# Reordering the memory key/value projection around the sample-token SSD: key-transpose copies, weight splits, spill DMAs and state transposes on four queues

A Trainium2 kernel in raw Bass, reviewed for correctness before it was run.

## The reference

~~~python
import math
import jax, jax.numpy as jnp
from jax import lax
import numpy as np
D_MODEL = 1024
BATCH = 1
SEQ = 1024
DEPTH = 1
DEC_BATCH = 8
DEC_SEQ = 4
PAST_LEN = 8192
PAGE_SIZE = 128
D_MIX = D_MODEL
D_POOL = D_MIX // 4
POOL_WINDOWS = (2, 4, 8, 16)
N_POOL_GROUPS = len(POOL_WINDOWS)
POOL_GW = D_POOL // N_POOL_GROUPS
POOL_BUF = max(POOL_WINDOWS) - 1
D_SSM = D_MIX - D_POOL
SSM_HEADDIM = 64
SSM_HEADS = D_SSM // SSM_HEADDIM
SSM_GROUPS = 2
SSM_HPG = SSM_HEADS // SSM_GROUPS
SSM_STATE = 128
CONV_W = 4
CONV_DIM = D_SSM + 2 * SSM_GROUPS * SSM_STATE
CHUNK = 128
D_IN = D_POOL + D_SSM + CONV_DIM + SSM_HEADS
N_MEM = 256
MEM_HEADS = 4
MEM_HD = D_MODEL // MEM_HEADS
D_FF = 2816
EPS = 1e-6
kernel_name = 'hybrid_pool_ssd_macaron_decode_step'
def rmsnorm(x, g):
    xf = x.astype(jnp.float32)
    y = xf * lax.rsqrt(jnp.mean(xf * xf, axis=-1, keepdims=True) + EPS)
    return (y * g.astype(jnp.float32)).astype(x.dtype)
def swiglu(h, w_gate, w_up, w_down):
    return (jax.nn.silu(h @ w_gate) * (h @ w_up)) @ w_down
def pool_mix(u, buf, start_pos, w_pool, pool_scale):
    b, t, _ = u.shape
    ext = jnp.concatenate([buf, u], axis=1)
    cs = jnp.cumsum(ext.astype(jnp.float32), axis=1)
    cs = jnp.concatenate([jnp.zeros_like(cs[:, :1]), cs], axis=1)
    pos = start_pos + jnp.arange(t)
    means = []
    for g, w in enumerate(POOL_WINDOWS):
        sl = slice(g * POOL_GW, (g + 1) * POOL_GW)
        hi = cs[:, POOL_BUF + 1:POOL_BUF + 1 + t, sl]
        lo = cs[:, POOL_BUF + 1 - w:POOL_BUF + 1 - w + t, sl]
        cnt = jnp.minimum(pos + 1, w).astype(jnp.float32)
        means.append((hi - lo) / cnt[None, :, None])
    mean = jnp.concatenate(means, axis=-1).astype(u.dtype)
    p = (mean - u).reshape(b, t, N_POOL_GROUPS, POOL_GW)
    out = jnp.einsum('btgc,gcd->btgd', p, w_pool).reshape(b, t, D_POOL) * pool_scale
    return out, ext[:, -POOL_BUF:]
def causal_conv(xbc, conv_buf, conv_w, conv_b):
    t = xbc.shape[1]
    ext = jnp.concatenate([conv_buf, xbc], axis=1)
    out = sum(ext[:, k:k + t] * conv_w[k] for k in range(CONV_W)) + conv_b
    return jax.nn.silu(out), ext[:, -(CONV_W - 1):]
def ssd_chunked(x, dt, a, bm, cm, h0, chunk):
    b, t = x.shape[:2]
    nc = t // chunk
    r = lambda z: z.reshape((b, nc, chunk) + z.shape[2:])
    xc, dtc, bc, cc = r(x), r(dt), r(bm), r(cm)
    acs = jnp.cumsum(dtc * a, axis=2)
    seg = acs[:, :, :, None] - acs[:, :, None, :]
    causal = (jnp.arange(chunk)[:, None] >= jnp.arange(chunk)[None, :])[None, None, :, :, None, None]
    decay = jnp.exp(jnp.where(causal, seg, -jnp.inf))
    scores = jnp.einsum('bclgn,bcsgn->bclsg', cc, bc)
    wgt = scores[..., None] * decay * dtc[:, :, None]
    y_diag = jnp.einsum('bclsgk,bcsgkp->bclgkp', wgt, xc)
    decay_end = jnp.exp(acs[:, :, -1:] - acs) * dtc
    states = jnp.einsum('bclgn,bclgk,bclgkp->bcgkpn', bc, decay_end, xc)
    chunk_decay = jnp.exp(acs[:, :, -1])
    def step(h, inp):
        st, dec = inp
        return h * dec[..., None, None] + st, h
    h_last, h_prev = lax.scan(step, h0, (jnp.moveaxis(states, 1, 0), jnp.moveaxis(chunk_decay, 1, 0)))
    h_prev = jnp.moveaxis(h_prev, 0, 1)
    y_off = jnp.einsum('bclgn,bcgkpn,bclgk->bclgkp', cc, h_prev, jnp.exp(acs))
    y = (y_diag + y_off).reshape(b, t, SSM_GROUPS, SSM_HPG, SSM_HEADDIM)
    return y, h_last
def token_mix(h, pool_buf, conv_buf, ssm_h0, start_pos, w_in, conv_w, conv_b, dt_bias, a_log,
              d_skip, ssm_norm, w_pool, pool_scale, w_out):
    b, t, _ = h.shape
    proj = h @ w_in
    u, z, xbc, dt_raw = jnp.split(proj, [D_POOL, D_POOL + D_SSM, D_POOL + D_SSM + CONV_DIM], axis=-1)
    pool_out, new_pool = pool_mix(u, pool_buf, start_pos, w_pool, pool_scale)
    xbc, new_conv = causal_conv(xbc, conv_buf, conv_w, conv_b)
    xs, bm, cm = jnp.split(xbc, [D_SSM, D_SSM + SSM_GROUPS * SSM_STATE], axis=-1)
    xs = xs.reshape(b, t, SSM_GROUPS, SSM_HPG, SSM_HEADDIM)
    bm = bm.reshape(b, t, SSM_GROUPS, SSM_STATE)
    cm = cm.reshape(b, t, SSM_GROUPS, SSM_STATE)
    dt = jax.nn.softplus(dt_raw.astype(jnp.float32) + dt_bias.astype(jnp.float32))
    dt = dt.reshape(b, t, SSM_GROUPS, SSM_HPG)
    a = -jnp.exp(a_log.astype(jnp.float32)).reshape(SSM_GROUPS, SSM_HPG)
    h0 = ssm_h0.astype(jnp.float32).reshape(b, SSM_GROUPS, SSM_HPG, SSM_HEADDIM, SSM_STATE)
    chunk = CHUNK if t % CHUNK == 0 else t
    y, h_last = ssd_chunked(xs, dt, a, bm, cm, h0, chunk)
    y = y + xs * d_skip.reshape(SSM_GROUPS, SSM_HPG, 1)
    y = y.reshape(b, t, D_SSM).astype(h.dtype)
    y = rmsnorm(y * jax.nn.silu(z), ssm_norm)
    out = jnp.concatenate([pool_out, y], axis=-1) @ w_out
    new_ssm = h_last.reshape(b, SSM_HEADS, SSM_HEADDIM, SSM_STATE)
    return out, new_pool, new_conv, new_ssm
def mem_kv(mem, g_mem, w_mem_k, w_mem_v):
    b = mem.shape[0]
    m = rmsnorm(mem, g_mem)
    k = (m @ w_mem_k).reshape(b, N_MEM, MEM_HEADS, MEM_HD)
    v = (m @ w_mem_v).reshape(b, N_MEM, MEM_HEADS, MEM_HD)
    return k, v
def cross_attn(h, k, v, w_xq, w_xo):
    b, t, _ = h.shape
    q = (h @ w_xq).reshape(b, t, MEM_HEADS, MEM_HD)
    s = jnp.einsum('bthd,bmhd->bhtm', q, k).astype(jnp.float32) * (MEM_HD ** -0.5)
    p = jax.nn.softmax(s, axis=-1).astype(v.dtype)
    o = jnp.einsum('bhtm,bmhd->bthd', p, v).reshape(b, t, D_MODEL)
    return o @ w_xo
def layer(x, k_mem, v_mem, pool_buf, conv_buf, ssm_h0, start_pos, lw):
    (g_ffn1, w1_gate, w1_up, w1_down, g_mix, w_in, conv_w, conv_b, dt_bias, a_log, d_skip,
     ssm_norm, w_pool, pool_scale, w_out, g_xq, w_xq, w_xo, g_ffn2, w2_gate, w2_up, w2_down) = lw
    x = x + 0.5 * swiglu(rmsnorm(x, g_ffn1), w1_gate, w1_up, w1_down)
    mix, new_pool, new_conv, new_ssm = token_mix(rmsnorm(x, g_mix), pool_buf, conv_buf, ssm_h0, start_pos,
                                                 w_in, conv_w, conv_b, dt_bias, a_log, d_skip, ssm_norm,
                                                 w_pool, pool_scale, w_out)
    x = x + mix
    x = x + cross_attn(rmsnorm(x, g_xq), k_mem, v_mem, w_xq, w_xo)
    x = x + 0.5 * swiglu(rmsnorm(x, g_ffn2), w2_gate, w2_up, w2_down)
    return x, new_pool, new_conv, new_ssm
def setup_inputs(seed: int = 0) -> dict:
    key = jax.random.key(seed)
    keys = iter(jax.random.split(key, 48))
    f32 = jnp.float32
    L = DEPTH
    def nrm(shape, scale):
        return jax.random.normal(next(keys), shape, f32) * scale
    def gain(shape):
        return 1.0 + 0.05 * jax.random.normal(next(keys), shape, f32)
    d = {}
    d['x_prompt'] = nrm((BATCH, SEQ, D_MODEL), 1.0)
    d['x_sample'] = nrm((DEC_BATCH, DEC_SEQ, D_MODEL), 1.0)
    d['mem_prompt'] = nrm((BATCH, N_MEM, D_MODEL), 1.0)
    d['cache_mem_k'] = nrm((L, DEC_BATCH, N_MEM, MEM_HEADS, MEM_HD), 1.0)
    d['cache_mem_v'] = nrm((L, DEC_BATCH, N_MEM, MEM_HEADS, MEM_HD), 1.0)
    d['state_pool'] = nrm((L, DEC_BATCH, POOL_BUF, D_POOL), 1.0)
    d['state_conv'] = nrm((L, DEC_BATCH, CONV_W - 1, CONV_DIM), 1.0)
    d['state_ssm'] = nrm((L, DEC_BATCH, SSM_HEADS, SSM_HEADDIM, SSM_STATE), 0.5)
    d['g_ffn1'] = gain((L, D_MODEL))
    d['w1_gate'] = nrm((L, D_MODEL, D_FF), D_MODEL ** -0.5)
    d['w1_up'] = nrm((L, D_MODEL, D_FF), D_MODEL ** -0.5)
    d['w1_down'] = nrm((L, D_FF, D_MODEL), D_FF ** -0.5)
    d['g_mix'] = gain((L, D_MODEL))
    d['w_in'] = nrm((L, D_MODEL, D_IN), D_MODEL ** -0.5)
    d['conv_w'] = nrm((L, CONV_W, CONV_DIM), CONV_W ** -0.5)
    d['conv_b'] = nrm((L, CONV_DIM), 0.02)
    dt0 = jnp.exp(jax.random.uniform(next(keys), (L, SSM_HEADS), f32, math.log(1e-3), math.log(1e-1)))
    d['dt_bias'] = dt0 + jnp.log(-jnp.expm1(-dt0))
    d['a_log'] = jnp.log(jax.random.uniform(next(keys), (L, SSM_HEADS), f32, 1.0, 16.0))
    d['d_skip'] = gain((L, SSM_HEADS))
    d['ssm_norm'] = gain((L, D_SSM))
    d['w_pool'] = nrm((L, N_POOL_GROUPS, POOL_GW, POOL_GW), POOL_GW ** -0.5)
    d['pool_scale'] = 0.5 + 0.1 * jax.random.normal(next(keys), (L, D_POOL), f32)
    d['w_out'] = nrm((L, D_MIX, D_MODEL), D_MIX ** -0.5)
    d['g_mem'] = gain((L, D_MODEL))
    d['w_mem_k'] = nrm((L, D_MODEL, D_MODEL), D_MODEL ** -0.5)
    d['w_mem_v'] = nrm((L, D_MODEL, D_MODEL), D_MODEL ** -0.5)
    d['g_xq'] = gain((L, D_MODEL))
    d['w_xq'] = nrm((L, D_MODEL, D_MODEL), D_MODEL ** -0.5)
    d['w_xo'] = nrm((L, D_MODEL, D_MODEL), D_MODEL ** -0.5)
    d['g_ffn2'] = gain((L, D_MODEL))
    d['w2_gate'] = nrm((L, D_MODEL, D_FF), D_MODEL ** -0.5)
    d['w2_up'] = nrm((L, D_MODEL, D_FF), D_MODEL ** -0.5)
    d['w2_down'] = nrm((L, D_FF, D_MODEL), D_FF ** -0.5)
    d['g_final'] = gain((D_MODEL,))
    return d
def reference(x_prompt, x_sample, mem_prompt, cache_mem_k, cache_mem_v, state_pool, state_conv, state_ssm,
              g_ffn1, w1_gate, w1_up, w1_down, g_mix, w_in, conv_w, conv_b, dt_bias, a_log, d_skip,
              ssm_norm, w_pool, pool_scale, w_out, g_mem, w_mem_k, w_mem_v, g_xq, w_xq, w_xo,
              g_ffn2, w2_gate, w2_up, w2_down, g_final):
    bp = x_prompt.shape[0]
    hp, hs = x_prompt, x_sample
    mk_p, mv_p, pool_p, conv_p, ssm_p = [], [], [], [], []
    pool_s, conv_s, ssm_s = [], [], []
    for l in range(DEPTH):
        lw = (g_ffn1[l], w1_gate[l], w1_up[l], w1_down[l], g_mix[l], w_in[l], conv_w[l], conv_b[l],
              dt_bias[l], a_log[l], d_skip[l], ssm_norm[l], w_pool[l], pool_scale[l], w_out[l],
              g_xq[l], w_xq[l], w_xo[l], g_ffn2[l], w2_gate[l], w2_up[l], w2_down[l])
        k_p, v_p = mem_kv(mem_prompt, g_mem[l], w_mem_k[l], w_mem_v[l])
        zero_pool = jnp.zeros((bp, POOL_BUF, D_POOL), x_prompt.dtype)
        zero_conv = jnp.zeros((bp, CONV_W - 1, CONV_DIM), x_prompt.dtype)
        zero_ssm = jnp.zeros((bp, SSM_HEADS, SSM_HEADDIM, SSM_STATE), jnp.float32)
        hp, pb, cb, sb = layer(hp, k_p, v_p, zero_pool, zero_conv, zero_ssm, 0, lw)
        mk_p.append(k_p)
        mv_p.append(v_p)
        pool_p.append(pb)
        conv_p.append(cb)
        ssm_p.append(sb)
        hs, pb2, cb2, sb2 = layer(hs, cache_mem_k[l], cache_mem_v[l], state_pool[l], state_conv[l],
                                  state_ssm[l], PAST_LEN, lw)
        pool_s.append(pb2)
        conv_s.append(cb2)
        ssm_s.append(sb2)
    y_prompt = rmsnorm(hp, g_final)
    y_sample = rmsnorm(hs, g_final)
    return (y_prompt, y_sample, jnp.stack(mk_p), jnp.stack(mv_p), jnp.stack(pool_p), jnp.stack(conv_p),
            jnp.stack(ssm_p), jnp.stack(pool_s), jnp.stack(conv_s), jnp.stack(ssm_s))
_drawn_inputs = setup_inputs
def setup_inputs(seed=0):
    import zlib
    import numpy as np
    out = dict(_drawn_inputs(seed))
    spreads = {}
    factors = {'d_skip': 3.27, 'g_xq': 8.0, 'g_ffn2': 3.847}
    for name, (base, spread) in spreads.items():
        noise = np.random.default_rng([zlib.crc32(name.encode()), seed]).standard_normal(out[name].shape)
        drawn = base * np.exp(spread * noise) if base else spread * noise
        out[name] = __import__('jax').numpy.asarray(drawn.astype(out[name].dtype))
    for name, factor in factors.items():
        out[name] = (out[name] * factor).astype(out[name].dtype)
    return out
~~~

## The kernel before

This version passed the check below.

Parts that the change does not touch are left out, as marked.

~~~python
from contextlib import ExitStack
import concourse.bass as bass
from concourse import mybir
F32 = mybir.dt.float32
F32R = mybir.dt.float32r
I32 = mybir.dt.int32
ALU = mybir.AluOpType
ACT = mybir.ActivationFunctionType
AX = mybir.AxisListType
P = 128
D = 1024
KT = D // P
SEQ = 1024
NB = 8
SL = 4
NS = NB * SL
T = SEQ + NS
TN = T // 3
NT = 3
LASTP = SEQ - 2 * TN
DFF = 2816
FT = DFF // P
CHUNKS = FT // 2
EPS = 1e-6
D_POOL, D_SSM, CONV_DIM, HEADS, HD, ST = 256, 768, 1280, 12, 64, 128
HG = HEADS // 2
CH = SEQ // P
Y_MID = (1, 3, 5)
YT = D_SSM // P
WINDOWS = (2, 4, 8, 16)
PBUF = 15
NMEM, MH, MHD = 256, 4, 256
ATT_SCALE = MHD ** -0.5
NHT = SEQ // P * MH
N_END, DG_END = 9, 45
S_MAX, S_SOFT, S_SCALE, S_BACK, S_VALUES, S_OUT, S_TURN = 17, 18, 19, 21, 22, 30, 31
G1, GMIX, GMEM, GXQ, GF2, GFIN, CW, CB, GSSM, PSC = 0, 8, 16, 24, 32, 40, 48, 88, 98, 104
NPAR = 106
U_F1, U_IN, U_MEM, U_KV, U_OUT, U_XQ, U_XO, U_F2 = 0, 66, 84, 86, 102, 110, 118, 126
U_END = U_F2 + 3 * FT
IN_BLOCKS = list(range(8, 18)) + [0, 1] + list(range(2, 8))
DT_TILES = ((0, 3 * P), (3 * P, 3 * P), (6 * P, T - 6 * P))
NORM_SUBS = ((0, 128), (128, 128), (256, 96))
TURNS = ((0, 0), (1, 0), (0, 1), (1, 1), (0, 2), (1, 2))
# ... lines 45 to 51 left out
def build(nc, A, O):
    ctx = ExitStack()
    with ctx:
# ... lines 55 to 61 left out
        KTB = KT * T * 4
# ... lines 63 to 109 left out
        NPRE = 3 + SEQ + NB * 7
# ... lines 111 to 117 left out
        NUE = PBUF + SEQ + NB * (PBUF + SL)
# ... lines 119 to 176 left out
        NTT = SEQ // P + 1
# ... lines 178 to 208 left out
        bank = [ctx.enter_context(nc.psum_tensor(f"bank{i}", [P, 512], F32)) for i in range(8)]
        x_spill = nc.dram_tensor("x_spill", [P, KT, T], F32).ap()
        kT_spill = nc.dram_tensor("kT_spill", [P, KT, NMEM], F32).ap()
        acs_row = nc.dram_tensor("acs_row", [CH * HEADS, P], F32).ap()
        eacs_row = nc.dram_tensor("eacs_row", [CH * HEADS, P], F32).ap()
        def sem(name):
            return ctx.enter_context(nc.semaphore(name))
# ... lines 216 to 222 left out
        kv_ev, kt_ready, kt_copied = sem("kv_ev"), sem("kt_ready"), sem("kt_copied")
        s_kvout, s_ktout = sem("s_kvout"), sem("s_ktout")
        n_hi, n_lo, n_sq, n_sum, n_st, n_ms, n_rs = (
            sem("n_hi"), sem("n_lo"), sem("n_sq"), sem("n_sum"), sem("n_st"), sem("n_ms"), sem("n_rs"))
# ... lines 227 to 306 left out
        def slot_of(w):
            return 2 + (w - U_KV) % 4 if U_KV <= w < U_OUT else w % 6
        def stat_index(v, n):
            return 3 * (1, 3, 4).index(v) + n
# ... lines 311 to 315 left out
        def wait_slot(eng, w, i):
            if isinstance(i, int):
                w, i = w + 6 * i, 0
                if U_KV <= w < U_OUT:
                    j = w - U_KV
                    if j < 4:
                        eng.wait_ge(p_ready, (48, 54)[j // 2])
# ... lines 323 to 349 left out
        def _(eng):
# ... lines 351 to 435 left out
                unit(U_IN + k, wv["w_in"][:, :, IN_BLOCKS[k] * P:(IN_BLOCKS[k] + 1) * P])
                if k % 2 and k < 17:
                    tail_out(k - 7)
                    tail_out(k - 6)
            mp = A["mem_prompt"].rearrange("a (t p) d -> p (a t) d", p=P)
            for t in range(2):
                unit(U_MEM + t, mp[:, t:t + 1, :])
            tail_out(10)
            tail_out(11)
            def kv_unit(j):
                half, k = j // 4 % 2, j % 4 * 2
                unit(U_KV + j, wv[("w_mem_k", "w_mem_v")[j // 8]][:, k:k + 2, 512 * half:512 * half + 512])
            def kv_out(hv):
                eng.wait_ge(kv_ev, 2 * hv + 2)
                out = O[("mem_k_prompt", "mem_v_prompt")[hv // 2]].rearrange("l a (t p) h d -> p (l a t) (h d)", p=P)
                eng.dma_start(out[:, :, 512 * (hv % 2):512 * (hv % 2) + 512], kst[:, :, :]).then_inc(s_kvout, 16)
            def kt_out(h):
                for p_ in range(2):
                    eng.wait_ge(kt_copied, 2 * h + p_ + 1)
                    eng.dma_start(kT_spill[:, 4 * h + 2 * p_:4 * h + 2 * p_ + 2, :], kts[p_][:, :, :]).then_inc(s_ktout, 16)
            def dec_load(q_):
                eng.dma_start(dec[(q_ - 1) % 3][:, :, :].rearrange("p h l -> p (h l)"),
                              acs_row.rearrange("r l -> (r l)")[HEADS * P * (q_ - 1):HEADS * P * q_].partition_broadcast(P))\
                   .then_inc(s_x[(q_ - 1) % 3], 16)
            def cea_load(q_):
                eng.dma_start(cea[q_ % 2][:, :, :].rearrange("p h l -> p (h l)"),
                              eacs_row.rearrange("r l -> (r l)")[P * HEADS * (q_ - 1):P * HEADS * q_].partition_broadcast(P))\
                   .then_inc(s_x[3], 16)
            def h0_load(b):
                if b >= 4:
                    eng.wait_ge(s_h0[b % 4], 16)
                eng.dma_start(h0[:, b, :, :], h0_in[:, YT * b:YT * b + YT, :]).then_inc(s_h0[b % 4], 16)
            for j in range(4):
                kv_unit(j)
            eng.wait_ge(p_ready, 54)
            for j in range(4, 12):
                kv_unit(j)
                h0_load(j - 4)
                if j == 8:
                    eng.wait_ge(acs_c, 1)
                    eng.dma_start(acs_row[:, :], acsT[:, :]).then_inc(s_x[4], 16)
                    eng.dma_start(eacs_row[:, :], eacsT[:, :]).then_inc(s_x[4], 16)
                if j == 7:
                    kv_out(0)
                    kt_out(0)
            kv_unit(12)
            kv_out(1)
            kt_out(1)
            for j in (13, 14, 15):
                kv_unit(j)
            kv_out(2)
            for k in range(2):
                unit(U_OUT + k, wv["w_out"][:, :, k * P:(k + 1) * P])
            eng.wait_ge(s_h0n, YT)
            eng.dma_start(h0_out[:, 0:4 * YT, :], h0[:, 0:4, :, :].rearrange("p b j n -> p (b j) n")).then_inc(s_h0[0], 16)
            eng.wait_ge(s_x[4], 48)
            eng.wait_ge(yo_ready, NB)
            eng.wait_ge(s_ktout, 64)
            dec_load(1)
            dec_load(2)
            kv_out(3)
            for j in range(YT):
                eng.wait_ge(s_h0n, YT + j + 1)
                eng.dma_start(h0_out.rearrange("p (b j) n -> p b j n", j=YT)[:, 4:8, j, :], h0[:, 4:8, j, :])\
                   .then_inc(s_h0o, 16)
                if j == 1:
                    eng.wait_ge(s_h0[0], 48)
                    dec_load(3)
            cea_load(2)
            for k in (2, 3):
                unit(U_OUT + k, wv["w_out"][:, :, k * P:(k + 1) * P])
            for q_ in range(2, CH):
                eng.wait_ge(yd_ready, q_)
                eng.wait_ge(c_ready, 2 * (q_ - 1))
                cea_load(q_ + 1)
                if q_ + 2 <= CH:
                    dec_load(q_ + 2)
                if q_ == 6:
                    for k in (4, 5):
                        unit(U_OUT + k, wv["w_out"][:, :, k * P:(k + 1) * P])
            for n in range(2):
                eng.wait_ge(c_sum, (4, 7)[n])
                eng.dma_start(x[:, 0:YT, cols(n)], x_spill[:, 0:YT, cols(n)]).then_inc(s_back[n], 16)
            eng.wait_ge(s_hoc, 1)
            eng.dma_start(O["ssm_prompt"].rearrange("l a (j e) d n -> (e d) (l a j) n", e=2), hout[:, :, :])\
# ... lines 521 to 536 left out
            eng.wait_ge(n_sq, 6)
            eng.wait_ge(s_ktout, 64)
            eng.wait_ge(s_kvout, 64)
            eng.dma_start(kT[:, :, :], kT_spill).then_inc(s_kv2, 16)
# ... lines 541 to 577 left out
            eng.wait_ge(s_kvout, 64)
            eng.wait_ge(s_ktout, 64)
            eng.wait_ge(s_dd, 16)
            eng.wait_ge(s_h0o, 16 * YT)
# ... lines 582 to 688 left out
        def _(eng):
            c = [0]
            def hi_unit(u0, j, i):
                w = u0 + j
                if isinstance(i, int) and w + 6 * i >= U_END:
# ... lines 694 to 697 left out
            def hi_pair(w):
                hi_unit(w, 0, 0)
                hi_unit(w, 1, 0)
            def link(ins):
                c[0] += 1
# ... lines 703 to 710 left out
            def x_evac(t):
                M = P if t < 8 else NS
# ... lines 713 to 715 left out
            def r_square(t):
                M = P if t < 8 else NS
# ... lines 718 to 729 left out
            def ffn(u0, f, i):
                for t in range(6):
                    ffn_turn(f, i, t)
                    if t == 0:
                        hi_unit(u0, 4, i)
                        hi_unit(u0, 5, i)
                    if t >= 4:
                        hi_unit(u0, 2 * t - 2, i)
                        hi_unit(u0, 2 * t - 1, i)
            def ffn_last_split(u0, f, v, base_, g):
                i = CHUNKS - 1
# ... lines 741 to 745 left out
                for t in range(4):
                    ffn_turn(f, i, t)
                    if t == 0:
                        hi_unit(u0, 4, i)
                        hi_unit(u0, 5, i)
                split(0)
                ffn_turn(f, i, 4)
                hi_unit(u0, 6, i)
                hi_unit(u0, 7, i)
                ffn_turn(f, i, 5)
                hi_unit(u0, 8, i)
                hi_unit(u0, 9, i)
                split(1)
                split(2)
            def ffn_last_rows(u0, f, base_):
                i = CHUNKS - 1
                for t in range(4):
                    ffn_turn(f, i, t)
                    if t == 0:
                        hi_unit(u0, 4, i)
                        hi_unit(u0, 5, i)
                for n in range(2):
                    eng.wait_ge(f_x, base_ - 24 + 8 * (n + 1))
# ... lines 769 to 787 left out
            eng.wait_ge(tr_act, 3)
            hi_unit(U_F1, 0, 0)
            for k in range(4):
                norm_hi(0, k, x, G1)
            hi_unit(U_F1, 1, 0)
            eng.wait_ge(tr_dve, 3)
            for k in range(4, KT):
                norm_hi(0, k, x, G1)
            x_evac(3)
            r_square(0)
            hi_unit(U_F1, 2, 0)
            r_square(1)
            hi_unit(U_F1, 3, 0)
            r_square(2)
            x_evac(4)
# ... lines 803 to 811 left out
            r_square(5)
            hi_unit(U_F1, 4, 0)
            hi_unit(U_F1, 5, 0)
            x_evac(7)
            ffn_turn(0, 0, 1)
# ... lines 817 to 829 left out
            for t in (4, 5):
                ffn_turn(0, 0, t)
                hi_unit(U_F1, 2 * t - 2, 0)
                hi_unit(U_F1, 2 * t - 1, 0)
            with eng.Fori(1, CHUNKS - 1) as i:
                ffn(U_F1, 0, i)
# ... lines 836 to 857 left out
            for pair in range(9):
# ... lines 859 to 875 left out
                for n in range(NT):
# ... lines 877 to 880 left out
                    if (pair, n) == (8, 1):
                        hi_pair(U_KV)
                    if pair >= 6:
                        for mm in range(2):
# ... lines 885 to 893 left out
            def kv_evict(hv):
# ... lines 895 to 897 left out
                    eng.wait_ge(kt_ready, 2 * hv)
                wait(eng, s_kvout, 16 * hv)
                for t in range(2):
                    eng.activation(kst[:, t, :], bank[6 + t][:, :], ACT.Copy, scale=nrm[:, 1, t:t + 1]).then_inc(kv_ev, 1)
            hi_unit(U_KV, 2, 0)
            eng.wait_ge(s_dexp, 1)
            link(eng.activation(ser[2][:, :, :], ser[1][:, :, :], ACT.Exp, scale=-1.0))
            eng.sem_inc(s_dexp, 1)
            link(eng.activation(expa[:, :, :], alog[:, :, :], ACT.Exp))
            eng.sem_inc(s_dexp, 1)
            hi_unit(U_KV, 3, 0)
            hi_unit(U_KV, 4, 0)
            kv_evict(0)
            eng.wait_ge(s_dec, 1)
            np_ = 8 * HEADS
            B7 = bank[3]
            fl = lambda t: t[:, :, :].rearrange("p c h -> p (c h)")
            link(eng.activation(acsT[:, :], bank[4][0:np_, 0:P], ACT.Copy))
            link(eng.activation(eacsT[:, :], acsT[:, :], ACT.Exp))
            eng.sem_inc(acs_c, 1)
            link(eng.activation(fl(dedt)[:, 0:np_], B7[:, np_:2 * np_], ACT.Exp))
            link(eng.activation(fl(cd)[:, 0:np_], B7[:, 2 * np_:3 * np_], ACT.Exp))
            link(eng.activation(fl(dedt)[0:NS, np_:np_ + HEADS], B7[0:NS, 3 * np_:3 * np_ + HEADS], ACT.Exp))
            link(eng.activation(ea_s[:, :, :].rearrange("p j t -> p (j t)"), bank[5][:, 0:YT * (NS + NB)], ACT.Exp))
            eng.sem_inc(s_dece, 1)
            for j in range(2):
                eng.wait_ge(t1, j + 1)
                eng.activation(xb[:, 512 * j:512 * j + 512], bank[j][0:NS, :], ACT.Copy).then_inc(t1_ev, 1)
            hi_unit(U_KV, 5, 0)
            eng.wait_ge(s_dec, 2)
            eng.activation(acs[:, :, :].rearrange("p c h -> p (c h)"), bank[4][:, P:P + np_], ACT.Copy)\
               .then_inc(acs_c, 1)
            eng.wait_ge(seg_ready, 1)
            eng.activation(ew[:, 0:HEADS * NS], bank[3][0:NS, 0:HEADS * NS], ACT.Exp).then_inc(e_done, 1)
            for j in (6, 7, 8):
                hi_unit(U_KV, j, 0)
            for b in range(NB):
                eng.wait_ge(s_h0t, 2 * b + 1)
                wait(eng, yo_ready, b - 1)
                eng.activation(h0T[:, b % 2, 0:512], bank[(0, 3)[b % 2]][:, :], ACT.Copy).then_inc(s_h0a, 1)
                if b == 0:
                    kv_evict(1)
                if b == 3:
                    kv_evict(2)
                if b < 7:
                    hi_unit(U_KV, 9 + b, 0)
            eng.wait_ge(yo_ready, NB)
            eng.activation(yb[:, :], bank[2][:, 0:3 * HD], ACT.Copy).then_inc(yc_done, 1)
            kv_evict(3)
            hi_pair(U_OUT)
            def decays(q_):
                d_ = dec[(q_ - 1) % 3]
                eng.wait_ge(s_x[(q_ - 1) % 3], 32 + 16 * ((q_ - 1) // 3 + 1))
                for g in range(2):
                    for h in range(HG * g, HG * g + HG):
                        ins = eng.activation(d_[:, h, :], d_[:, h, :], ACT.Relu, bias=acs[:, q_ - 1, h:h + 1], scale=-1.0)
                    link(ins)
                    eng.activation(d_[:, HG * g:HG * g + HG, :], d_[:, HG * g:HG * g + HG, :], ACT.Exp, scale=-1.0).then_inc(e_done, 1)
            def take_b(q_):
                eng.wait_ge(xd_ready, 2 + q_)
                wait(eng, st_ready, q_ - 2)
                if q_ == 2:
                    eng.wait_ge(s_h0st, 2 * YT)
                eng.activation(btok[q_ % 2][:, :, :].rearrange("p g n -> p (g n)"), bank[1][:, 256:512], ACT.Copy).then_inc(t1_ev, 1)
            def y_square(q_):
                M, tok = chunk(q_)[1:]
                eng.wait_ge(y_ev, q_ + 1)
                if q_ == 0:
                    eng.wait_ge(g_done, 1)
                eng.activation(z[:, :, tok], xs[:, :, tok], ACT.Square).then_inc(r_sq, 1)
            eng.wait_ge(s_h0x, 2)
            eng.wait_ge(xd_ready, 2)
            for j in range(YT):
                for e in range(2):
                    half = slice(64 * e, 64 * e + 64)
                    ins = eng.activation(dsk[half, j, :], ident[half, half], ACT.Copy, scale=dskip[half, j:j + 1])
            link(ins)
            take_b(1)
            eng.wait_ge(acs_c, 2)
            decays(1)
            for q_ in range(1, CH + 1):
                if q_ < CH:
                    decays(q_ + 1)
                    take_b(q_ + 1)
                y_square(q_ - 1)
                if q_ in (2, 4):
                    hi_unit(U_OUT, q_ // 2 + 1, 0)
            def pool_hi(n):
                eng.activation(h_hi[:, 0:2, cols(n)], pool_out[:, :, cols(n)], ACT.Copy).then_inc(po_hi, 1)
# ... lines 987 to 1061 left out
            def y_out(t):
                M = P if t < 8 else NS
# ... lines 1064 to 1069 left out
        def _(eng):
# ... lines 1071 to 1083 left out
            def norm_sum(v, n):
# ... lines 1085 to 1087 left out
                eng.tensor_tensor(sq[:, 0, :], sq[:, 0, :], sq[:, 1, :], ALU.add).then_inc(n_sum, 1)
            def w_split(u, i=0):
                w = u + 6 * i
                if isinstance(w, int) and w >= U_END:
# ... lines 1092 to 1095 left out
            def w_pair(w):
                w_split(w)
                w_split(w + 1)
            def norm_rs(v, n):
                w, sl = stat_index(v, n), slice(3 * n, 3 * n + 3)
# ... lines 1101 to 1118 left out
            def x_evac(t):
                M = P if t < 8 else NS
# ... lines 1121 to 1166 left out
            def ffn_head(u0, f, i):
                w_split(u0 + 2, i)
                w_split(u0 + 3, i)
                ffn_gate(f, i, 0)
                ffn_up(f, i, 0)
                ffn_gate(f, i, 1)
                ffn_mid(f, i, 0)
                ffn_up(f, i, 1)
                w_split(u0 + 4, i)
                w_split(u0 + 5, i)
                for t in (2, 3):
                    ffn_gate(f, i, t)
                    ffn_mid(f, i, t - 1)
                    ffn_up(f, i, t)
            def ffn_tail(u0, f, i, low=None):
# ... lines 1182 to 1188 left out
                ffn_up(f, i, 4)
                w_split(u0 + 6, i)
                ffn_gate(f, i, 5)
                ffn_mid(f, i, 4)
                w_split(u0 + 7, i)
                ffn_up(f, i, 5)
                for n in (1, 2):
# ... lines 1196 to 1208 left out
            x_evac(2)
            w_split(U_F1)
            eng.wait_ge(tr_dve, 3)
            for k in range(4):
                norm_lo(0, 0, k, x, G1)
            w_split(U_F1 + 1)
            for k in range(4, KT):
                norm_lo(0, 0, k, x, G1)
            x_evac(3)
            x_evac(4)
            w_split(U_F1 + 2)
            w_split(U_F1 + 3)
            x_stats(0)
            x_evac(5)
# ... lines 1223 to 1228 left out
            ffn_mid(0, 0, 0)
            w_split(U_F1 + 4)
            w_split(U_F1 + 5)
            ffn_up(0, 0, 1)
            x_stats(1)
# ... lines 1234 to 1257 left out
            ffn_up(0, last, 4)
            w_split(U_F1 + 6, last)
            ffn_gate(0, last, 5)
            ffn_mid(0, last, 4)
            w_split(U_F1 + 7, last)
            ffn_up(0, last, 5)
            for m in range(KT):
# ... lines 1265 to 1341 left out
            evict_in(0, 1, 1)
            w_split(U_F1 + 8, last)
            w_split(U_F1 + 9, last)
            norm_rs(1, 2)
            norm_factors(1, 2)
# ... lines 1347 to 1407 left out
            for i in range(2):
# ... lines 1409 to 1413 left out
                L = NUE
# ... lines 1415 to 1456 left out
            for n in range(NT):
# ... lines 1458 to 1461 left out
                if n == 1:
                    w_pair(U_KV)
                    eng.wait_ge(r_sq, 11)
                    link(eng.tensor_scalar(nrm[:, 0, 0:2], nrm[:, 3, 0:2], 1.0 / D, EPS, ALU.mult, ALU.add))
# ... lines 1466 to 1477 left out
            eng.sem_inc(s_dexp, 1)
            w_split(U_KV + 2)
            link(eng.tensor_scalar(mx[:, :, :], raw[:, :, :], 0.0, None, ALU.max))
            eng.wait_ge(s_dexp, 2)
# ... lines 1482 to 1485 left out
            link(eng.tensor_scalar(qq[:, :, :], zz[:, :, :], 1.0 / 17, None, ALU.mult))
            w_split(U_KV + 3)
            for k in (15, 13, 11, 9, 7, 5, 3):
                link(eng.scalar_tensor_tensor(out=qq[:, :, :], in0=qq[:, :, :], scalar=1.0 / k, in1=zz[:, :, :],
# ... lines 1490 to 1498 left out
            eng.sem_inc(s_decd, 1)
            w_split(U_KV + 4)
            eng.wait_ge(s_dece, 1)
            link(eng.tensor_tensor(dedt[0:NS, 8, :], dedt[0:NS, 8, :], dt_[0:NS, 8, :], ALU.mult))
# ... lines 1503 to 1520 left out
                eng.wait_ge(t1, 2 * q_ + 2)
                link(eng.tensor_tensor(xdt[o][:, 8:12, :], bank[1][:, 0:256].rearrange("p (h d) -> p h d", d=HD), by_dt(8, 12),
                                       ALU.mult))
                eng.sem_inc(xd_ready, 1)
            def mask_scores(q_):
                eng.wait_ge(sc_ready, q_ + 1)
                link(eng.tensor_tensor(sm[q_ % 2][:, :, :], bank[2][:, 0:256].rearrange("p (g l) -> p g l", g=2),
                                       bc(upper[:, :].unsqueeze(1), [P, 2, P]), ALU.mult))
                eng.sem_inc(sm_done, 1)
            def weigh(q_):
                for g in range(2):
                    eng.wait_ge(e_done, 2 * q_ + g)
                    e3 = dec[(q_ - 1) % 3][:, g * HG:(g + 1) * HG, :]
                    eng.tensor_tensor(e3, e3, bc(sm[q_ % 2][:, g, :].unsqueeze(1), [P, HG, P]), ALU.mult).then_inc(wg_ready, 1)
            def scale_c(q_):
                eng.wait_ge(s_x[3], 32 + 16 * (q_ - 1))
                for g in range(2):
                    c3 = cea[q_ % 2][:, g * HG:(g + 1) * HG, :]
                    eng.tensor_tensor(c3, c3, bc(bcT[:, 2 + g, (q_ - 1) * P:q_ * P].unsqueeze(1), [P, HG, P]), ALU.mult)\
                       .then_inc(c_ready, 1)
            def gate_chunk(q_):
                tok = chunk(q_)[2]
                a, b = (bank[i] for i in y_pair(q_))
                eng.wait_ge(yd_ready, q_ + 1)
                link(eng.tensor_tensor(xs[:, 0:4, tok], a[:, :].rearrange("p (j l) -> p j l", j=4), z[:, 0:4, tok], ALU.mult))
                link(eng.tensor_tensor(xs[:, 4:6, tok], b[:, 0:256].rearrange("p (j l) -> p j l", j=2), z[:, 4:6, tok], ALU.mult))
                eng.sem_inc(y_ev, 1)
            def update_state(q_):
                tail_ = bank[y_pair(q_ + 1)[1]][:, 256:512]
                eng.wait_ge(st_ready, q_)
                if q_ > 1:
                    eng.wait_ge(hc_ready, q_ - 1)
                    link(eng.tensor_tensor(hT[:, 0:512], hc[:, 0:512], bank[7][:, :], ALU.add))
                    link(eng.tensor_tensor(hT[:, 512:768], hc[:, 512:768], tail_, ALU.add))
                else:
                    link(eng.tensor_copy(hT[:, 0:512], bank[7][:, :]))
                    link(eng.tensor_copy(hT[:, 512:768], tail_))
                eng.sem_inc(h_upd, 1)
            def kt_copy(h):
                for p_ in range(2):
                    eng.wait_ge(kt_ready, 2 * h + p_ + 1)
                    if h:
                        eng.wait_ge(s_ktout, 16 * (p_ + 1))
                    elif p_:
                        for s in range(2):
                            eng.wait_ge(tail_d[s], 16 * (2 * 5 + 9))
                    eng.tensor_copy(kts[p_][:, :, :].rearrange("p a b -> p (a b)"), bank[(2, 4)[p_]][:, :]).then_inc(kt_copied, 1)
            eng.wait_ge(s_mask, 1)
            tri = up_s[:, 0:NS]
            eng.tensor_tensor(ud[:, 0:HEADS * NS].rearrange("p (h l) -> p h l", h=HEADS), bc(tri.unsqueeze(1), [NS, HEADS, NS]),
                              bc(dta[0:NS, 8, :].unsqueeze(2), [NS, HEADS, NS]), ALU.mult).then_inc(ud_ready, 1)
            w_split(U_KV + 5)
            kt_copy(0)
            tok = slice(SEQ, T)
            eng.wait_ge(sc_ready, 1)
            link(eng.tensor_tensor(sm_s[:, 0:2 * NS].rearrange("p (g l) -> p g l", g=2),
                                   bank[0][0:NS, 0:2 * NS].rearrange("p (g l) -> p g l", g=2),
                                   bc(tri.unsqueeze(1), [NS, 2, NS]), ALU.mult))
            eng.sem_inc(sm_done, 1)
            for g in range(2):
                eng.wait_ge(e_done, 1)
                e3 = ew[:, g * HG * NS:(g + 1) * HG * NS].rearrange("p (h l) -> p h l", h=HG)
                eng.tensor_tensor(e3, e3, bc(sm_s[:, g * NS:(g + 1) * NS].unsqueeze(1), [NS, HG, NS]), ALU.mult)\
                   .then_inc(wg_ready, 1)
            w_split(U_KV + 6)
            eng.wait_ge(yd_ready, 1)
            for g in range(2):
                link(eng.tensor_copy(ytok[:, 384 * g:384 * g + 384], y_bank(g)[0:NS, 0:384]))
            eng.sem_inc(yc_done, 1)
            w_pair(U_KV + 7)
            eng.wait_ge(yt_ready, 1)
            for j in range(YT):
                ins = eng.scalar_tensor_tensor(out=xs[:, j, tok], in0=xs[:, j, tok], scalar=dskip[:, j:j + 1],
                                               in1=bank[5][:, NS * j:NS * j + NS], op0=ALU.mult, op1=ALU.add)
            link(ins)
            for g in range(2):
                eng.tensor_tensor(bx[:, g, :, :],
                                  bc(xb[:, D_SSM + P * g:D_SSM + P * g + P].unsqueeze(1), [NS, NB, P]),
                                  bc(up_s[:, NS:NS + NB].unsqueeze(2), [NS, NB, P]), ALU.mult).then_inc(s_h0x, 1)
            def add_state(i):
                half, j = i // YT, i % YT
                bs = slice(4 * half, 4 * half + 4)
                eng.wait_ge(s_h0st, i + 1)
                eng.wait_ge(h0_sc, 4 * half + 4)
                eng.tensor_tensor(h0[:, bs, j, :], h0[:, bs, j, :],
                                  bx_bank(i)[:, :].rearrange("p (b n) -> p b n", b=4), ALU.add).then_inc(s_h0n, 1)
            for b in range(NB):
                eng.wait_ge(s_h0t, 2 * b + 2)
                wait(eng, yo_ready, b - 1)
                eng.tensor_copy(h0T[:, b % 2, 512:768], bank[(1, 4)[b % 2]][:, 0:256]).then_inc(s_h0d, 1)
                if b == 0:
                    kt_copy(1)
                if b > 4:
                    add_state(2 * (b - 5) + 1)
                if b < 7:
                    w_split(U_KV + 9 + b)
                if b >= 4:
                    add_state(2 * (b - 4))
            eng.wait_ge(yt_ready, 2)
            t3 = hT[:, 0:YT * NS].rearrange("p (j t) -> p j t", j=YT)
            for c_, q_, p0, p1, x_ in ((192, 0, 0, P, 0), (320, 1, 0, P, 2), (0, 0, 0, HD, 1), (0, 1, HD, P, 1)):
                ins = eng.tensor_tensor(t3[p0:p1, x_:YT:3, :],
                                        bank[2][p0:p1, c_:c_ + P].rearrange("p (g h t) -> p g h t", g=2, h=2)[:, :, q_, :],
                                        ea_s[p0:p1, x_:YT:3, 0:NS], ALU.mult)
            link(ins)
            link(eng.tensor_tensor(xs[:, :, tok], xs[:, :, tok], t3, ALU.add))
            eng.sem_inc(y_ev, 1)
# ... lines 1628 to 1637 left out
            for q_ in range(1, CH + 1):
# ... lines 1639 to 1646 left out
                if q_ in (2, 4):
                    w_split(U_OUT + q_ // 2 + 1)
            def pool_low(n):
                eng.wait_ge(po_hi, 7 + n)
# ... lines 1651 to 1860 left out
            ffn_up(1, 0, 1)
            w_split(U_F2 + 4)
            w_split(U_F2 + 5)
            norm_factors(4, 1)
            ffn_gate(1, 0, 2)
# ... lines 1866 to 1877 left out
            def y_out(t):
                M = P if t < 8 else NS
# ... lines 1880 to 1928 left out
        def _(eng):
# ... lines 1930 to 1945 left out
            def x_turn(t):
                M = P if t < 8 else NS
# ... lines 1948 to 1956 left out
            def x_spread(g):
                eng.wait_ge(x_dg, 3 * g + 3)
                wait(eng, x_rb, g)
                for c_ in range(3):
                    M = P if 3 * g + c_ < 8 else NS
# ... lines 1962 to 2000 left out
            FXB = (0, 24 * CHUNKS + 48)
# ... lines 2002 to 2124 left out
            def dt_turn(c_):
                eng.wait_ge(dt_copied, c_ + 1)
                a, w_ = DT_TILES[c_]
                for t in range(a // P, (a + w_ + P - 1) // P):
                    M = min(P, T - t * P)
# ... lines 2130 to 2161 left out
            def kv_half(j, kk):
                hv, s = j // 4, slot_of(U_KV + j)
                if kk == 0:
                    eng.wait_ge(w_ready, U_KV + j + 1)
                    if j % 4 == 0:
                        wait(eng, kv_ev, 2 * hv)
# ... lines 2168 to 2177 left out
            def key_turn(h):
                eng.wait_ge(kv_ev, 2 * h + 2)
                for p_ in range(2):
                    wait(eng, kt_copied, p_ + 1 if h else 0)
                    if p_ and not h:
                        eng.wait_ge(acs_c, 2)
                    for c_ in range(4):
                        d_, t = c_ // 2, c_ % 2
                        mm = eng.transpose(bank[(2, 4)[p_]][:, c_ * P:(c_ + 1) * P],
                                           kst[:, t, (2 * p_ + d_) * P:(2 * p_ + d_ + 1) * P], ident[:, :])
                    mm.then_inc(kt_ready, 1)
            for pair in range(9):
# ... lines 2190 to 2276 left out
            scores_bc(0)
            kv_unit(5)
            tok = slice(SEQ, T)
            eng.wait_ge(e_done, 1)
            eng.wait_ge(xd_ready, 1)
            for h in range(HEADS):
                if h % HG == 0:
                    eng.wait_ge(wg_ready, h // HG + 1)
                mm = eng.matmul(y_bank(h // HG)[0:NS, HD * (h % HG):HD * (h % HG) + HD], ew[:, NS * h:NS * h + NS],
                                xdt_s[:, h, :], start=True, stop=True)
            mm.then_inc(yd_ready, 1)
            kv_unit(6)
            eng.wait_ge(yc_done, 1)
            for j in range(YT):
                mm = eng.transpose(bank[5][:, NS * j:NS * j + NS], ytok[:, P * j:P * j + P], ident[0:NS, 0:NS])
            mm.then_inc(yt_ready, 1)
            kv_unit(7)
            eng.wait_ge(sm_done, 1)
            def turn_state(b):
                eng.wait_ge(s_h0[b % 4], 16 * (b // 4 + 1))
                if b == 1:
                    eng.wait_ge(kt_copied, 4)
                wait(eng, s_h0a, b - 1)
                wait(eng, s_h0d, b - 1)
                for j in range(YT):
                    bk = bank[((0, 1), (3, 4))[b % 2][j // 4]]
                    mm = eng.transpose(bk[:, P * (j % 4):P * (j % 4) + P], h0[:, b, j, :], ident[:, :])
                    if j in (3, 5):
                        mm.then_inc(s_h0t, 1)
            def new_state(i):
                half, j = i // YT, i % YT
                if i == 0:
                    eng.wait_ge(s_h0x, 2)
                    eng.wait_ge(xd_ready, 2)
                wait(eng, s_h0n, i if i <= YT else i - 2)
                eng.matmul(bx_bank(i)[:, :], xde_s[:, 2 * j:2 * j + 2, :].rearrange("p a b -> p (a b)"),
                           bx[:, j // 3, 4 * half:4 * half + 4, :].rearrange("p a b -> p (a b)"), start=True,
                           stop=True).then_inc(s_h0st, 1)
            turn_state(0)
            for b in range(NB):
                if b == 0:
                    key_turn(1)
                kv_half(8 + b, 0)
                if b >= 4:
                    new_state(2 * (b - 4))
                kv_half(8 + b, 1)
                if b + 1 < NB:
                    turn_state(b + 1)
                eng.wait_ge(s_h0a, b + 1)
                eng.wait_ge(s_h0d, b + 1)
                if b == 0:
                    eng.wait_ge(s_mask, 2)
                for g in range(2):
                    for half in range(2):
                        c_, p_ = 384 * g + 192 * half, NS * (2 * g + half)
                        mm = eng.matmul(bank[2][p_:p_ + NS, 0:192], cm[:, g, NS * b:NS * b + NS], h0T[:, b % 2, c_:c_ + 192],
                                        start=b == 0, stop=b == NB - 1)
                mm.then_inc(yo_ready, 1)
                if 4 <= b < 7:
                    new_state(2 * (b - 4) + 1)
            turn_x(1)
            eng.wait_ge(yc_done, 2)
            for c_, a in ((192, 0), (320, 64)):
                eng.transpose(bank[2][:, c_:c_ + P], yb[:, a:a + P], ident[:, :])
            for p_, a in ((0, P), (HD, 0)):
                mm = eng.matmul(bank[2][p_:p_ + HD, 0:P], yb[:, a:a + HD], ident[:, :], start=True, stop=True)
            mm.then_inc(yt_ready, 1)
            for i in range(7, 2 * YT):
                new_state(i)
                if i == 8:
                    scores_bc(1)
            def chunk_y(q_):
                a, b = (bank[i] for i in y_pair(q_))
                tok = chunk(q_)[2]
                wait(eng, y_ev, q_ - 1)
                if q_ < 3:
                    eng.wait_ge(s_h0n, 2 * YT)
                if q_ == 1:
                    eng.wait_ge(kv_ev, 8)
                    eng.wait_ge(e_done, 3)
                eng.wait_ge(xd_ready, 2 + q_)
                wait(eng, h_upd, q_ - 1)
                for j in range(YT):
                    o = a[:, P * j:P * j + P] if j < 4 else b[:, P * (j - 4):P * (j - 4) + P]
                    heads = [(2 * j + e, o[64 * e:64 * e + 64, :]) for e in range(2)]
                    for e in range(2):
                        half = slice(64 * e, 64 * e + 64)
                        eng.matmul(o[half, :], dsk[half, j, :], xs[half, j, tok], start=True, stop=False)
                    if j % 3 == 0:
# ... lines 2366 to 2412 left out
            def y_spread(g):
# ... lines 2414 to 2417 left out
                for c_ in range(3):
                    M = P if 3 * g + c_ < 8 else NS
# ... lines 2420 to 2536 left out
            def y_half(t, h):
                M = P if t < 8 else NS
# ... lines 2539 to 2556 left out
            def y_stat(group):
                for c_, t in enumerate((range(5), range(5, 9))[group]):
                    M = P if t < 8 else NS
# ... lines 2560 to 2590 left out
_INS = ['x_prompt', 'x_sample', 'mem_prompt', 'cache_mem_k', 'cache_mem_v', 'state_pool', 'state_conv', 'state_ssm',
# ... lines 2592 to 2594 left out
_OUTS = [('y_prompt', (1, SEQ, D)), ('y_sample', (NB, SL, D)), ('mem_k_prompt', (1, 1, NMEM, MH, MHD)),
# ... lines 2596 to 2599 left out
def kernel(**inputs):
# ... lines 2601 to 2606 left out
    for name in _INS:
        a = _np.ascontiguousarray(inputs[name])
        arrays[f"in_{name}_dram"] = a
        ins[name] = nc.dram_tensor(f"in_{name}_dram", a.shape, _mybir.dt.from_np(a.dtype), kind="ExternalInput").ap()
    for name, shape in _OUTS:
        outs[name] = nc.dram_tensor(f"out_{name}_dram", shape, _mybir.dt.float32, kind="ExternalOutput").ap()
# ... lines 2613 to 2616 left out
~~~

## The change

The change removes stalls where the memory K/V projection interleaves with the sample-token state work. The Vector queue splits weight unit 6 before the masked scores and postpones the copy of the first transposed keys. The DMA queue accordingly issues the first key outputs after unit 8 and the decay rows. ScalarE splits unit 12 before evicting the third K/V half, and TensorE fills its wait for that eviction with the state transpose of batch 5 and the first new-state matmul. The second key copy now waits for both earlier spill DMAs.

~~~diff
--- before.py
+++ after.py
@@ -474,9 +474,9 @@
                 if j == 8:
                     eng.wait_ge(acs_c, 1)
                     eng.dma_start(acs_row[:, :], acsT[:, :]).then_inc(s_x[4], 16)
                     eng.dma_start(eacs_row[:, :], eacsT[:, :]).then_inc(s_x[4], 16)
-                if j == 7:
+                if j == 8:
                     kv_out(0)
                     kt_out(0)
             kv_unit(12)
             kv_out(1)
@@ -936,12 +936,12 @@
                 wait(eng, yo_ready, b - 1)
                 eng.activation(h0T[:, b % 2, 0:512], bank[(0, 3)[b % 2]][:, :], ACT.Copy).then_inc(s_h0a, 1)
                 if b == 0:
                     kv_evict(1)
+                if b < 7:
+                    hi_unit(U_KV, 9 + b, 0)
                 if b == 3:
                     kv_evict(2)
-                if b < 7:
-                    hi_unit(U_KV, 9 + b, 0)
             eng.wait_ge(yo_ready, NB)
             eng.activation(yb[:, :], bank[2][:, 0:3 * HD], ACT.Copy).then_inc(yc_done, 1)
             kv_evict(3)
             hi_pair(U_OUT)
@@ -1559,9 +1559,9 @@
             def kt_copy(h):
                 for p_ in range(2):
                     eng.wait_ge(kt_ready, 2 * h + p_ + 1)
                     if h:
-                        eng.wait_ge(s_ktout, 16 * (p_ + 1))
+                        eng.wait_ge(s_ktout, 32)
                     elif p_:
                         for s in range(2):
                             eng.wait_ge(tail_d[s], 16 * (2 * 5 + 9))
                     eng.tensor_copy(kts[p_][:, :, :].rearrange("p a b -> p (a b)"), bank[(2, 4)[p_]][:, :]).then_inc(kt_copied, 1)
@@ -1569,9 +1569,9 @@
             tri = up_s[:, 0:NS]
             eng.tensor_tensor(ud[:, 0:HEADS * NS].rearrange("p (h l) -> p h l", h=HEADS), bc(tri.unsqueeze(1), [NS, HEADS, NS]),
                               bc(dta[0:NS, 8, :].unsqueeze(2), [NS, HEADS, NS]), ALU.mult).then_inc(ud_ready, 1)
             w_split(U_KV + 5)
-            kt_copy(0)
+            w_split(U_KV + 6)
             tok = slice(SEQ, T)
             eng.wait_ge(sc_ready, 1)
             link(eng.tensor_tensor(sm_s[:, 0:2 * NS].rearrange("p (g l) -> p g l", g=2),
                                    bank[0][0:NS, 0:2 * NS].rearrange("p (g l) -> p g l", g=2),
@@ -1581,9 +1581,9 @@
                 eng.wait_ge(e_done, 1)
                 e3 = ew[:, g * HG * NS:(g + 1) * HG * NS].rearrange("p (h l) -> p h l", h=HG)
                 eng.tensor_tensor(e3, e3, bc(sm_s[:, g * NS:(g + 1) * NS].unsqueeze(1), [NS, HG, NS]), ALU.mult)\
                    .then_inc(wg_ready, 1)
-            w_split(U_KV + 6)
+            kt_copy(0)
             eng.wait_ge(yd_ready, 1)
             for g in range(2):
                 link(eng.tensor_copy(ytok[:, 384 * g:384 * g + 384], y_bank(g)[0:NS, 0:384]))
             eng.sem_inc(yc_done, 1)
@@ -2315,13 +2315,16 @@
             turn_state(0)
             for b in range(NB):
                 if b == 0:
                     key_turn(1)
+                if b == 4:
+                    turn_state(b + 1)
+                    new_state(0)
                 kv_half(8 + b, 0)
-                if b >= 4:
+                if b > 4:
                     new_state(2 * (b - 4))
                 kv_half(8 + b, 1)
-                if b + 1 < NB:
+                if b + 1 < NB and b != 4:
                     turn_state(b + 1)
                 eng.wait_ge(s_h0a, b + 1)
                 eng.wait_ge(s_h0d, b + 1)
                 if b == 0:
~~~

## The check

The check is the build for the chip, then a run in the instruction-level simulator with its race detector on. The run must end, and the outputs must be finite and agree with the reference within bounds. The ways it can end:

A. it passes
B. a data race: two accesses to the same memory (SBUF, PSUM or DRAM) that nothing orders, a PSUM bank conflict among them
C. a semaphore race: a wait that different increments can meet, or an increment or clear that is not ordered with a wait and can change what the wait sees
D. deadlock or hang: instructions wait on each other for ever, whether the build finds the cycle, the simulator stops, or the run times out
E. NaN or inf turns up in an output or on the way
F. wrong values: finite, but they differ from the reference by more than the check allows
G. a read of memory that was never written or still holds another tile's data, or an access out of bounds
H. the build refuses the kernel: no space, an operand or instruction that the hardware rules do not allow, or a check of the builder such as low-precision accumulation
I. the chip stops the program with an error

## The review, before the run

**1. Banks 2 and 4 under the later `kt_copy(0)` (least trusted).** `key_turn(0)` fills banks 2 and 4. Formerly `kt_copy(0)` preceded both `wg_ready` increments, so PE's sample Y matmuls could not start before that copy. Now `wg_ready` reaches 2 first, and the matmuls into `y_bank(g)` may run beside the copy.

PE's writes between the two key turns are:
- scores, in bank 0;
- K/V, in banks 6 and 7;
- Y, in `y_bank`;
- Y transposes, in bank 5;
- `turn_state(0)`, in banks 0 and 1.

`key_turn(1)` waits for `kt_copied` 1 and 2. `turn_state(1)`, in banks 3 and 4, waits for 4. Only `y_bank` is open, because its definition is not shown. If it included bank 2 or 4, this would be a race and the same-bank collision that the Trainium skill's PSUM page describes.

The indirect evidence is favourable. The Y matmuls wait on `e_done` 1, the read of bank 3. Sample scores sit in bank 0, although chunk scores use bank 2, which suggests that banks 2 and 4 were kept for keys. Banks 1 and 3 would fit, but this is inference.

**2. Vector order and deadlock.** `w_split(U_KV + 6)` needs unit 6 and its high part. ScalarE makes that part after `seg_ready` and `e_done` 1. `seg_ready` needs `ud_ready`, which DVE raises before split 5. PE needs only split 5 before the Y matmuls. Unit 6's DMA follows units 4 and 5, and its high part needs unit 2's slot. No visible wait closes a cycle. Split order stays 5, 6, 7, 8, so `w_ready` counts agree.

**3. DMA queue.** Unit 8, `h0_load(4)` and the two decay-row DMAs now precede `kv_out(0)` and `kt_out(0)`. Unit 8 reuses unit 4's slot, which PE releases without the key copy. `kt_out(0)` waits for `kt_copied` 1 and 2, which need `sc_ready`, `e_done` and `kt_ready`, but not unit 9. `kv_evict(1)` needs `s_kvout` 16 only at b = 0. The total for `s_x[4]` is still 48.

**4. `s_ktout`.** The first two spills contribute 32, so both second copies now wait for the whole total. The Trainium skill's DMA page says increments from DMAs sharing a semaphore can mix, so 32 is safer than the old 16. Both DMAs are issued before any later key spill, and `kt_out(1)` needs `kt_copied` 3, so its increments cannot satisfy the first wait.

**5. ScalarE at b = 3.** `hi_unit(U_KV + 12)` needs unit 12, whose slot is released by unit 8 at b = 0. Its DMA is issued before `kv_out(1)` and does not depend on `kv_evict(2)`. That eviction still precedes PE's wait for `kv_ev` 6.

**6. PE at b = 4.** `turn_state(5)` needs `s_h0[1]` 32 and `s_h0a`, `s_h0d` 4. PE already waited for the latter two at the end of b = 3, so banks 3 and 4 are free. It raises `s_h0t` to 12, once, because the later call is skipped by `b != 4`. `new_state(0)` runs once, with its `s_h0x` 2 and `xd_ready` 2 waits intact. `new_state(1)` waits for `s_h0n` 1, from `add_state(0)` at DVE b = 4, which needs only `s_h0st` 1 and `h0_sc` 4. `h0T` reuse still follows `yo_ready`.

**7. SBUF and values.** The life of `kts` starts later and ends as before; the `tail_d` wait remains. `kst` is still guarded by `s_kvout` and `kt_ready`. No shape, dtype, accumulation order or start flag changes, and no new uninitialised read appears.

Chances: A 77%, B 12%, C 3%, D 4%, E 0.5%, F 1.5%, G 1%, H 0.5%, I 0.5%.

Forecast: A.

## The result

The version passed the check. It also gave the right result on a Trainium2 chip.

## An earlier try

An earlier version of this change failed with a semaphore race:

~~~text
SemaphoreRace: DVE (I-3810) waits for semaphore $126 s_ktout >= 16, which can be met by SP (I-425) (incremented it to 16) and also by SP (I-427) (incremented it to 32): on hardware the wait may pass after either.
~~~

From that version to this one:

~~~diff
--- before.py
+++ after.py
@@ -1554,19 +1554,19 @@
                     link(eng.tensor_tensor(hT[:, 512:768], hc[:, 512:768], tail_, ALU.add))
                 else:
                     link(eng.tensor_copy(hT[:, 0:512], bank[7][:, :]))
                     link(eng.tensor_copy(hT[:, 512:768], tail_))
                 eng.sem_inc(h_upd, 1)
             def kt_copy(h):
                 for p_ in range(2):
                     eng.wait_ge(kt_ready, 2 * h + p_ + 1)
                     if h:
-                        eng.wait_ge(s_ktout, 16 * (p_ + 1))
+                        eng.wait_ge(s_ktout, 32)
                     elif p_:
                         for s in range(2):
                             eng.wait_ge(tail_d[s], 16 * (2 * 5 + 9))
                     eng.tensor_copy(kts[p_][:, :, :].rearrange("p a b -> p (a b)"), bank[(2, 4)[p_]][:, :]).then_inc(kt_copied, 1)
             eng.wait_ge(s_mask, 1)
             tri = up_s[:, 0:NS]
             eng.tensor_tensor(ud[:, 0:HEADS * NS].rearrange("p (h l) -> p h l", h=HEADS), bc(tri.unsqueeze(1), [NS, HEADS, NS]),
                               bc(dta[0:NS, 8, :].unsqueeze(2), [NS, HEADS, NS]), ALU.mult).then_inc(ud_ready, 1)
             w_split(U_KV + 5)
~~~

## Which parts matter

Each of these was run through the same check:

- the change without its part at lines 478 to 478 (from `if j == 7:`) of the kernel before: passed the check
- the change without its part at lines 940 to 943 (from `if b == 3:`) of the kernel before: passed the check
- the change without its part at lines 1563 to 1563 (from `eng.wait_ge(s_ktout, 16 * (p_ + 1))`) of the kernel before: failed with a semaphore race ("SemaphoreRace: DVE (I-3810) waits for semaphore $126 s_ktout >= 16, which can be met by SP (I-425) (incremented it to 16) and also by SP (I-427) (incremented it to 32): on hardware the wait may pass after either.")

## Why

**The wait on `s_ktout` (decided by runs).** `kt_out(0)` issues two DMAs, from `kts[0]` and `kts[1]`, and each ends in `.then_inc(s_ktout, 16)`. The second waits only for `kt_copied` 2, not for the first DMA, so both can be in flight together. `kt_copy(1)` then overwrites both buffers.

With `eng.wait_ge(s_ktout, 16 * (p_ + 1))` the first overwrite waits for 16. The earlier try failed there, and so did the run with only this part left out: the wait "can be met by SP (I-425) (incremented it to 16) and also by SP (I-427) (incremented it to 32)". The danger is real: the Trainium skill's page "DMA: Bandwidth & Descriptors" says that engine completions of two DMAs sharing a semaphore can add up to 16 before the first has landed.

`eng.wait_ge(s_ktout, 32)` names the whole sum of the two DMAs. No other increment can stand in: `kt_out(1)` first waits for `kt_copied` 3, which DVE raises only after this wait. The later waits for 64 are unchanged.

**What is not settled here.** The kernel before used 16 and passed. Two visible differences are that `kt_out(0)` then stood before unit 8's DMA, and that the copy came earlier on DVE. Which of them, if either, kept the detector from reporting the old wait is not shown. The run without the part at line 478 kept the wait for 32, so it does not test this.

**`kst`.** `kv_out(0)` now leaves later. `kv_evict(1)` still waits for `s_kvout` 16, and `kv_out(1)` needs `kv_ev` 4, so only one output increment can meet that wait.

**The later `kt_copy(0)`.** It now stands after the second `wg_ready` increment, so PE may write `y_bank` during the copy of banks 2 and 4. The definition of `y_bank` is left out; the pass with the race detector is the evidence that they do not clash. The next users are guarded: `key_turn(1)` waits for `kt_copied` 1 and 2, and `turn_state(1)` waits for 4 before it writes banks 3 and 4. The `yo_ready` matmuls into bank 2 follow it on PE.

**DMA order against DVE order.** `kt_out(0)` blocks its queue until `kt_copied` 2. DVE now splits unit 6 before that copy, and units 7 and 8 after it. Unit 6's DMA stands ahead of `kt_out(0)` at either position, and the run without the part at line 478 passed. Suppose `kt_out(0)` stood at `j == 7`, before unit 8's DMA, and DVE's split of unit 8 stood before `kt_copy(0)`. The queue would then wait for the copy, and the copy for unit 8 (not run).

**ScalarE at b = 3.** Leaving this part out also passed, so the check passes with either order of `hi_unit(U_KV, 9 + b, 0)` and `kv_evict(2)`.

**PE at b = 4.** `turn_state(5)` waits for `s_h0a` and `s_h0d` 4, which PE already saw at the end of b = 3, so banks 3 and 4 are free. `b != 4` keeps the call single, and `s_h0t` reaches 12 after six turns. Without that guard, batch 5 would be turned twice, `s_h0t` would reach 14 early, and DVE's wait for batch 6 could pass too soon (not run). `if b > 4` likewise keeps `new_state(0)` single. That matmul now precedes the `kv_ev` 6 wait in `kv_half(12, 0)`. It keeps its waits on `s_h0x` 2 and `xd_ready` 2; `bx_bank` is left out, so only the pass covers its bank.

The DVE and PE moves were not run one at a time.

## On a chip

The chip gave the right result, but one right result does not show every order in which the DMA engines can post their increments. The Trainium skill's page "DMA: Bandwidth & Descriptors" says those engines finish independently, so the support for all orders is the wait for the full 32, read from the code. How often the old wait for 16 would misfire on a chip is not shown.

## The review in hindsight

The forecast A was right. The deciding step was section 4: it counted 32 from the first two spills, named the danger of mixed increments, and showed that `kt_out(1)` needs `kt_copied` 3, so no later spill can meet the wait. The earlier try and the run without that part confirm that the change does not pass without this wait.

The review called 32 "safer than the old 16", which is weaker than the evidence: with the other parts in place, 16 fails the check. Its least trusted place was `y_bank`, a fair choice given that the definition is left out.

One gap is real. Section 6 checked the semaphores of `new_state(0)` but not its bank. The matmul moved ahead of the `kv_ev` 6 wait inside `kv_half(12, 0)`, and `bx_bank(0)` should have been listed as open beside `y_bank`. The pass shows no clash there.

## What to carry to other kernels

When copies and DMAs are moved against each other, count again how many DMAs on one semaphore can be in flight at each wait. If more than one can be, wait for the running total that includes them all, or give each its own semaphore: a wait for the first one's share can be met by another's increments, and an earlier version that passed with the smaller number does not vouch for the new order. Then check that no increment beyond that total can occur before the wait while a DMA that it counts may still be in flight, as `kt_copied` 3 ensures here.
